# A change to a kernel

A Trainium2 kernel in raw Bass. Each change is traced through the code before it is run; then its result is given, and at the end why.

## The inputs

From the reference program:

~~~python
D_MODEL = 2048
BATCH = 1
SEQ = 256
DEPTH = 1
CHUNK = 64
PLE_DIM = 256
DN_HEADS = 16
DN_HEAD_DIM = 128
DN_WIDTH = DN_HEADS * DN_HEAD_DIM
SHORT_CONV = 4
CONV_CH = D_MODEL
CONV_KERNEL = 31
N_BRANCHES = 2
EPS = 1e-6
IN_SIZES = (3 * DN_WIDTH,
            DN_WIDTH,
            DN_HEADS,
            DN_HEADS,
            2 * CONV_CH,
            CONV_CH,
            N_BRANCHES * D_MODEL)
IN_COLS = sum(IN_SIZES)
N_HEADS = 16
QK_NOPE_DIM = 128
ROPE_DIM = 64
V_HEAD_DIM = 128
Q_LORA_RANK = 512
KV_LORA_RANK = 512
MLA_WIDTH = N_HEADS * V_HEAD_DIM
CONV_WIDTH = D_MODEL
CONV_K = 3
ROPE_THETA = 10000.0
RMS_EPS = 1e-6
BLOCK_Q = 128
IN_SPLIT = [
    Q_LORA_RANK,
    KV_LORA_RANK,
    ROPE_DIM,
    MLA_WIDTH,
    CONV_WIDTH,
    CONV_WIDTH,
    CONV_WIDTH,
    CONV_WIDTH,
    D_MODEL,
    D_MODEL,
]
IN_TOTAL = sum(IN_SPLIT)
_drawn_inputs = setup_inputs
def setup_inputs(seed=0):
    out = dict(first_inputs(seed))
    for name, value in second_inputs(seed + 1).items():
        if name != "x":
            out[name + "_2"] = value
    return out
def setup_inputs(seed=0):
    import zlib
    import numpy as np
    out = dict(_drawn_inputs(seed))
    spreads = {}
    factors = {'b_gate': 8.0,
     'b_dw': 2.892,
     'ln_b': 6.536,
     'pre_norm_g_2': 2.822,
     'q_a_norm_g_2': 8.0,
     'kv_a_norm_g_2': 8.0,
     'post_norm_g_2': 5.432}
    for name, (base, spread) in spreads.items():
        noise = np.random.default_rng([zlib.crc32(name.encode()), seed]).standard_normal(out[name].shape)
        drawn = base * np.exp(spread * noise) if base else spread * noise
        out[name] = __import__('jax').numpy.asarray(drawn.astype(out[name].dtype))
    for name, factor in factors.items():
        out[name] = (out[name] * factor).astype(out[name].dtype)
    return out
~~~

## The kernel

This version passes the check below. Parts that the changes do not touch are left out, as marked.

~~~python
from contextlib import ExitStack
import concourse.bass as bass
from concourse import mybir
ALU = mybir.AluOpType
ACT = mybir.ActivationFunctionType
AX = mybir.AxisListType
F32 = mybir.dt.float32
F32R = mybir.dt.float32r
I32 = mybir.dt.int32
P = 128
TOK = 256
TT = TOK // P
D = 2048
KT = D // P
NB = 512
NJ = D // NB
CT = NB // P
CHUNK_KT = 4
CHUNK = CHUNK_KT * NB
HALF = CHUNK // 2
RAW = 4
HL = 4
LEAD = 3
LO_CREDIT = 2 * RAW
# ... lines 25 to 27 left out
HEADS, DK = 16, 128
SEQ_CHUNK = 64
# ... lines 30 to 35 left out
SHORT = 4
# ... lines 37 to 64 left out
R_DW, R_BDW, R_LNG, R_LNB, R_GPRE, R_GPRE2, R_CW2, R_SC = 0, 31, 32, 33, 34, 35, 36, 40
N_ROWS = R_SC + 3 * SHORT
# ... lines 67 to 77 left out
SMALL_DECAYS, SMALL_MEAN, SMALL_RSTD, SMALL_P = range(1, 5)
ROW_SLOT = P // KT
SLOT_GAINS, SLOT_SC = R_LNG // ROW_SLOT, R_SC // ROW_SLOT
N_GAINS = R_CW2 + 3 - R_LNG
# ... lines 82 to 92 stand in the diff
        self.kn, self.hn, self.bn = len(halves), sum(n for n, _ in halves), blocks
def plan():
    full = (2, HALF)
    order = [
        ("GLU0", 1, [full] * 4, 1),
        ("BA", 1, [(1, KT * 2 * HEADS)], 0),
# ... lines 99 to 121 left out
        for _ in range(iters):
# ... lines 123 to 131 left out
        self.eng, self.sem, self.n = eng, sem, 0
    def inc(self, ins):
        ins.then_inc(self.sem, 1)
        self.n += 1
    def wait(self, lag=0):
# ... lines 137 to 150 left out
def build_layer(nc, t, out):
# ... lines 152 to 154 left out
    def sem(name):
        if name not in sems:
            sems[name] = ctx.enter_context(nc.semaphore(name))
        return sems[name]
    def sb(name, shape, dt=F32, stack=ctx):
        return stack.enter_context(nc.sbuf_tensor(name, shape, dt))
# ... lines 161 to 176 left out
    with ctx:
# ... lines 178 to 185 left out
        ones_mean = sb("ones_mean", [P, P])
        pc = sb("pc", [P, KT, N_ROWS])
        pc2 = sb("pc2", [P, N_ROWS2])
        lnh = sb("lnh", [P, KT, 2])
# ... lines 190 to 204 left out
        w_hi = sb("w_hi", [P, HL, HALF], F32R)
        w_lo = sb("w_lo", [P, HL, HALF], F32R)
# ... lines 207 to 209 left out
        with ExitStack() as st:
# ... lines 211 to 237 left out
            lnsq = s1("lnsq", [P, CT, TOK])
            lnt = s1("lnt", [P, CT, TOK])
            luh, lul = s1("luh", [P, CT, TOK], F32R), s1("lul", [P, CT, TOK], F32R)
            var = s1("var", [P, TT])
            rows = s1("rows", [P, TOK])
# ... lines 243 to 249 stand in the diff
            qtok, qd = s1("qtok", [P, TT, GH, DK]), s1("qd", [P, TT, GH, DK])
            ktok, kb = s1("ktok", [P, TT, GH, DK]), s1("kb", [P, TT, GH, DK])
# ... lines 252 to 268 left out
            gy = sb("gy", [P, TT, D], F32, st)
# ... lines 270 to 314 left out
        acc = ctx.enter_context(nc.psum_tensor("acc", [P, 2, TT, NB], F32))
        X = ctx.enter_context(nc.psum_tensor("aux", [P, 4, NB], F32))
        landed = [sem(f"raw_landed{i}") for i in range(RAW)]
        hi_ready, lo_ready, w_used = sem("hi_ready"), sem("lo_ready"), sem("w_used")
        acc_free = [sem("acc0_free"), sem("acc1_free")]
        def used(ph, hl, i=0):
            return HL + ph.h0 + hl + 1 + i * ph.hn
        def freed(ph, bl, i=0):
            return 2 * ((ph.b0 + bl) // 2) + 2 + i * ph.bn
        block = ctx.enter_context(nc.Block())
        @block.sync
        def _(sp):
            def load(ph, cl, src, i=0, shape=None):
                k = ph.k0 + cl
                if k >= RAW:
                    last = max(h for h, (c, _, _) in enumerate(HALVES) if c == k - RAW)
                    sp.wait_ge(lo_ready, LO_CREDIT + last + 1 + i * ph.hn)
                elif not isinstance(i, int):
                    sp.wait_ge(lo_ready, LO_CREDIT + 2 * (k - RAW) + 1 + i * ph.hn)
# ... lines 334 to 342 left out
            def rows(src):
                return src.rearrange("r (k c) -> (r k) c", c=P)
            def place(r, n):
                slot, at = divmod(r * KT, P)
                return crow[at:at + n * KT, slot]
            for r, name in ((R_GPRE, "g_pre"), (R_LNG, "ln_g"), (R_LNB, "ln_b")):
                sp.dma_start(place(r, 1), rows(t[name])).then_inc(sem("gains_rows_landed"), 16)
            sp.dma_start(place(R_GPRE2, 1), rows(t["pre_norm_g_2"].rearrange("(a n) -> a n", a=1))).then_inc(sem("gains_rows_landed"), 16)
            sp.dma_start(place(R_CW2, TAPS2), rows(t["conv_w_2"])).then_inc(sem("gains_rows_landed"), 16)
# ... lines 352 to 355 left out
            sp.dma_start(place(R_BDW, 1), rows(t["b_dw"])).then_inc(sem("rows_landed"), 16)
# ... lines 357 to 410 left out
        def _(pool):
# ... lines 412 to 471 left out
            def bias(i):
# ... lines 473 to 479 left out
            bias(0)
            c.restart()
            with pool.Fori(0, PH["GLU"].iters) as i:
                gates_out(i)
# ... lines 484 to 493 stand in the diff
            def inverse_norm(i, dst, src, n, post):
                pool.wait_ge(sem("qk_square"), i * 2 + (n + 1))
                c.step()
                c.link(g.tensor_scalar(dcol[:, dst], dcol[:, src], 0.25, EPS, ALU.mult, ALU.add))
                c.link(g.tensor_tensor(dcol[:, dst], dcol[:, dst], neg_half[:, 0:1].to_broadcast([P, TT, GH]), ALU.pow))
# ... lines 499 to 522 left out
            def delta_out(d):
                pool.wait_ge(sem("oT_lo"), 2 * (d + 1))
                for n, tile in ((0, oh), (1, ol)):
                    pool.dma_start(oT_dram[n, bass.ds(d, 1)].rearrange("a p n -> p (a n)"),
                                   tile[:].rearrange("p a b -> p (a b)")).then_inc(sem("oT_out"), 16)
                pool.wait_ge(sem("oT_out"), 32 * (d + 1))
            def reload(src, dst, ph, i, q):
# ... lines 530 to 540 stand in the diff
            c.link(g.memset(uwide[:], 0.0))
            pool.sem_inc(sem("zeros_ready"), 1)
            c.restart()
# ... lines 544 to 632 left out
        def _(act):
            c = Chain(act, sem("act_order"))
            A = nc.scalar.activation
            def split(h, i=0, hn=0, kn=0):
# ... lines 637 to 640 left out
                act.wait_ge(w_used, h + 1 + i * hn)
                nc.scalar.copy(w_hi[:, h % HL, 0:n], raw[:, k % RAW, x * HALF:x * HALF + n]).then_inc(hi_ready, 1)
            def ahead(ph, hl, i=0):
                split(ph.h0 + hl + LEAD, i, ph.hn, ph.kn)
            def sig(ins, name, value):
                ins.then_inc(sem(name), 1)
                act.wait_ge(sem(name), value)
# ... lines 648 to 650 left out
            def x_scaled(q):
                A(xt[:, 0, q * NB:(q + 1) * NB], xt[:, 0, q * NB:(q + 1) * NB], ACT.Copy, scale=stat[:, 2:3]).then_inc(sem("xn0_ready"), 1)
            def stationary_hi(dst, kt, bank, scale_col, tr_sem, tr_value, hi_sem, hi_value):
                act.wait_ge(tr_sem, tr_value)
                c.inc(A(dst[:, kt], X[:, bank, 0:TOK], ACT.Copy, scale=scale_col[0]))
                sig(A(dst[:, kt + 1], X[:, bank, TOK:2 * TOK], ACT.Copy, scale=scale_col[1]), hi_sem, hi_value)
# ... lines 657 to 675 left out
            def decays_exp():
                act.wait_ge(sem("small_done"), SMALL_DECAYS)
# ... lines 678 to 690 left out
            def half_tanh(dst, s, done, name=None, half=lambda n: 0.5):
                act.wait_ge(w_used, done)
                for n in range(TT):
                    ins = A(dst[:, n], acc[:, s, n], ACT.Tanh, scale=half(n))
                    if name is None:
                        ins.then_inc(acc_free[s], 1)
# ... lines 697 to 708 left out
            def gate_tanh(kind, tile, ph, bl, i, value):
                act.wait_ge(acc_free[kind], freed(ph, bl, i))
# ... lines 711 to 732 left out
            with act.Fori(0, ph.iters) as i:
                for hl in range(ph.hn):
                    ahead(ph, hl, i)
                    if hl == 3:
                        act.wait_ge(sem("conv_done"), i + 1)
# ... lines 738 to 742 left out
                    if hl == 24:
                        act.wait_ge(acc_free[1], freed(ph, -1, i))
# ... lines 745 to 747 left out
            for hl in range(ph.hn):
                ahead(ph, hl)
                if hl == 3:
                    act.wait_ge(sem("conv_done"), NJ)
# ... lines 752 to 759 left out
            def z_block(j):
                if j:
                    act.wait_ge(acc_free[1 - j % 2], freed(PH["ZB"], j - 1))
# ... lines 763 to 768 left out
            def z_steps(hl):
                if at_block(hl, 0) is not None:
                    z_block(at_block(hl, 0))
                if at_block(hl, 3) is not None:
                    szT_copy(at_block(hl, 3))
# ... lines 774 to 786 stand in the diff
                        if not first:
                            act.wait_ge(sem(("qT_tr", "kT_tr")[n]), i * 2)
                        c.inc(nc.scalar.copy(dst[:, 0].rearrange("p h d -> p (h d)"), X[:, 2]))
# ... lines 790 to 809 stand in the diff
                            act.wait_ge(sem("tok_tr"), i * 3 + n)
                        sig(A(cth[:].rearrange("p t n -> p (t n)"), cy[:].rearrange("p h n -> p (h n)"), ACT.Tanh, scale=0.5),
# ... lines 812 to 823 left out
            def bank_copies(dst, banks, tr, dv, name, per=2, at=0):
                for x in range(TT):
                    act.wait_ge(sem(tr), dv(per, at + x + 1))
                    sig(nc.scalar.copy(dst[:, x].rearrange("p h d -> p (h d)"), X[:, banks[x]]), name, dv(per, at + x + 1))
            def delta(hl, dv):
# ... lines 829 to 841 left out
                if hl in (18, 20, 22, 24):
                    n = (hl - 18) // 2
                    x, rows = n // 2, slice(n % 2 * SEQ_CHUNK, (n % 2 + 1) * SEQ_CHUNK)
# ... lines 845 to 856 left out
                if hl == 30:
                    act.wait_ge(sem("oT_tr"), dv(1, 1))
                    for q in range(2):
# ... lines 860 to 904 stand in the diff
            c.restart()
            with act.Fori(1, NJ) as i:
# ... lines 907 to 931 left out
            def evac_square(dst, ssq, scratch, ph, bl, i, scale=lambda x: 1.0):
                s = (ph.b0 + bl) % 2
                act.wait_ge(w_used, used(ph, 8 * bl + 7, i))
                for x in range(TT):
                    c.link(A(dst(x), acc[:, s, x], ACT.Copy, scale=scale(x)))
                for x in range(TT):
                    A(scratch(x), dst(x), ACT.Square, accum_out=ssq(x)).then_inc(acc_free[s], 1)
                act.wait_ge(acc_free[s], freed(ph, bl, i))
            act.wait_ge(sem("small_done"), SMALL_P)
# ... lines 941 to 953 left out
            for hl in range(ph.hn):
                ahead(ph, hl)
                if hl % 2:
                    act.wait_ge(w_used, used(ph, hl))
                    for s in range(2):
                        for x in range(TT):
                            nc.scalar.copy(e[:, x, (hl - 1 + s) * NB:(hl + s) * NB], acc[:, s, x]).then_inc(acc_free[s], 1)
            def stationary_block(dst, j, base, scale=lambda kt: 1.0):
                act.wait_ge(sem("op_tr"), base - OP_X1 + j + 1)
                bank0 = 2 * (j % 2)
                for q in range(2):
                    for a in range(2):
                        kt = CT * j + 2 * q + a
# ... lines 967 to 1021 left out
            def heads_evac(dst, bl, i, n=NB):
                act.wait_ge(w_used, used(ph, 2 * bl + 1, i))
                for x in range(TT):
                    nc.scalar.copy(dst(x), acc[:, bl % 2, x, 0:n]).then_inc(acc_free[bl % 2], 1)
# ... lines 1026 to 1029 left out
            with act.Fori(0, ph.iters) as i:
                for hl in range(ph.hn):
# ... lines 1032 to 1051 left out
                    if hl == 16:
                        act.wait_ge(w_used, used(ph, 15, i))
                        for x in range(TT):
                            A(cg[:, x], acc[:, 0, x], ACT.Copy, scale=rstd2(x)).then_inc(acc_free[0], 1)
# ... lines 1056 to 1110 left out
        def _(dve):
# ... lines 1112 to 1114 left out
            def sig(ins, name, value):
                ins.then_inc(sem(name), 1)
                dve.wait_ge(sem(name), value)
# ... lines 1118 to 1128 left out
            def rep(ap, n):
                return ap.unsqueeze(1).to_broadcast([P, n, ap.shape[1]])
# ... lines 1131 to 1135 left out
            def gated(dst, tanh, s, done, free):
                dve.wait_ge(w_used, done)
                for x in range(TT):
                    V.scalar_tensor_tensor(dst(x), tanh(x), 1.0, acc[:, s, x], ALU.add, ALU.mult).then_inc(acc_free[s], 1)
                dve.wait_ge(acc_free[s], free)
            dve.sem_inc(lo_ready, LO_CREDIT)
            c.inc(V.memset(upad[:, :, 0:TAPS - 1], 0.0))
            c.wait()
            dve.sem_inc(sem("conv_done"), 1)
# ... lines 1145 to 1202 left out
            def narrow_copy():
                dve.wait_ge(w_used, used(PH["BA"], 0))
# ... lines 1205 to 1230 left out
            def glu(ph, bl, i, sg_free, value):
                dve.wait_ge(acc_free[0], sg_free)
# ... lines 1233 to 1235 left out
            def gate_bias(kind, ph, bl, i, value):
                dve.wait_ge(sem("bias_landed"), 32 * value)
                dve.wait_ge(w_used, used(ph, 8 * bl + 7, i))
                for x in range(TT):
                    V.tensor_tensor((gtA, gtB)[kind][:, x], acc[:, kind, x], bgt[:, kind, :], ALU.add).then_inc(acc_free[kind], 1)
# ... lines 1241 to 1272 left out
            with dve.Fori(0, ph.iters) as i:
# ... lines 1274 to 1287 left out
                dve.sem_inc(sem("conv_done"), 1)
# ... lines 1289 to 1306 left out
            gate_bias(1, ph, 1, 0, NJ)
            ph = PH["ZB"]
# ... lines 1309 to 1323 stand in the diff
                    z_gate(at_block(hl, 1))
                conv_steps(steps, 16 + hl, 4, 44)
# ... lines 1326 to 1343 stand in the diff
                            c.wait(GH - 1)
                            win, w = cpad[:, h, k:k + TOK], wq4[:, n, h, k:k + 1]
# ... lines 1346 to 1352 left out
                    if hl == silu:
                        dve.wait_ge(sem("cth_ready"), i * 3 + (n + 1))
                        sig(V.scalar_tensor_tensor(flat(cth), flat(cth), 1.0, flat(cy), ALU.add, ALU.mult), "s_ready", i * 3 + (n + 1))
                    if hl == back + 2 and n < 2:
# ... lines 1357 to 1363 stand in the diff
                    dve.sem_inc(sem("kb_ready"), 1)
            def z_silu(ph, i):
                dve.wait_ge(sem("tanh_ready"), i + (TANH_Z + 1))
                gated(lambda x: sz[:, x].rearrange("p h d -> p (h d)"), lambda x: cth[:, x], 1, used(ph, 31, i), freed(ph, 3, i))
            def delta(hl, dv):
# ... lines 1369 to 1415 left out
                for n in range(NCH):
                    x, rows = n // 2, slice(n % 2 * SEQ_CHUNK, (n % 2 + 1) * SEQ_CHUNK)
# ... lines 1418 to 1439 left out
                if hl == 31:
                    for q in range(2):
                        dve.wait_ge(sem("oT_hi"), dv(2, q + 1))
                        sig(V.scalar_tensor_tensor(ol[:, 2 * q:2 * q + 2], X[:, q].rearrange("p (a b) -> p a b", a=2), pc2[:, R2_DN:R2_DN + 1],
                                                   oh[:, 2 * q:2 * q + 2].bitcast(F32), ALU.mult, ALU.subtract), "oT_lo", dv(2, q + 1))
            dve.wait_ge(sem("gate_out"), 32 * NJ)
# ... lines 1446 to 1476 stand in the diff
            c.restart()
            with dve.Fori(1, NJ) as i:
# ... lines 1479 to 1503 left out
            def merged_lo(hi, lo, j, base):
                for q in range(2):
                    dve.wait_ge(sem("m_hi"), 2 * (base + j) + q + 1)
                    kt = slice(CT * j + 2 * q, CT * j + 2 * q + 2)
# ... lines 1508 to 1519 left out
            def mix_gain(j):
                js = slice(j * NB, (j + 1) * NB)
                dve.wait_ge(acc_free[j % 2], freed(PH["MIX"], j))
# ... lines 1523 to 1533 left out
            dve.wait_ge(acc_free[1], freed(ph, NJ - 1))
# ... lines 1535 to 1555 left out
            def ple(j):
                js = slice(j * NB, (j + 1) * NB)
                dve.wait_ge(sem("tanh_ready"), TANH_PLE + j + 1)
                for x in range(TT):
                    V.scalar_tensor_tensor(e[:, x, js], pth[:, x], 1.0, e[:, x, js], ALU.add, ALU.mult).then_inc(acc_free[j % 2], 1)
                dve.wait_ge(acc_free[j % 2], freed(ph, j))
# ... lines 1562 to 1611 left out
            dve.wait_ge(w_used, used(PH["KR"], 0))
# ... lines 1613 to 1640 left out
            with dve.Fori(0, ph.iters) as i:
                for hl in range(ph.hn):
# ... lines 1643 to 1645 left out
                    if hl == 5:
                        dve.wait_ge(acc_free[1], freed(ph, 1, i))
# ... lines 1648 to 1670 left out
                    if hl == 24:
                        dve.wait_ge(acc_free[0], freed(ph, 4, i))
                        dve.wait_ge(w_used, used(ph, 23, i))
                        for x in range(TT):
                            V.scalar_tensor_tensor(cg[:, x], acc[:, 1, x], rstd2(x), cg[:, x], ALU.mult, ALU.mult).then_inc(acc_free[1], 1)
# ... lines 1676 to 1688 left out
                dve.wait_ge(w_used, used(ph, 39, i))
                for x in range(TT):
                    V.scalar_tensor_tensor(zs[:, x], acc[:, 1, x], rstd2_squared(x), zs[:, x], ALU.mult, ALU.mult).then_inc(acc_free[1], 1)
# ... lines 1692 to 1740 left out
            def out_gain(j):
                js = slice(j * NB, (j + 1) * NB)
                dve.wait_ge(acc_free[j % 2], freed(PH["OUT"], j))
# ... lines 1744 to 1753 left out
            dve.wait_ge(acc_free[1], freed(ph, NJ - 1))
# ... lines 1755 to 1763 left out
        def _(pe):
            T = nc.tensor
            r1, r2 = (r1h, r1l), (r2h, r2l)
            def gemm(ph, hl, i, ops, kt0, bl, start, stop, n=NB, off=0, kts=2):
                h, b = ph.h0 + hl, ph.b0 + bl
                s = b % 2
                pe.wait_ge(lo_ready, LO_CREDIT + h + 1 + i * ph.hn)
                if start and b >= 2:
                    pe.wait_ge(acc_free[s], 2 * (b // 2) + i * ph.bn)
                for k in range(kts):
                    at = slice(k * NB + off, k * NB + off + n)
                    for x in range(TT):
                        xs_ = slice(x * P, (x + 1) * P)
                        for m, (a, w) in enumerate(((ops[0], w_hi), (ops[0], w_lo), (ops[1], w_hi))):
                            ins = T.matmul(acc[:, s, x, 0:n], a[:, kt0 + k, xs_], w[:, h % HL, at],
                                           start=start and k == 0 and m == 0, stop=stop and k == kts - 1 and m == 2)
                ins.then_inc(w_used, 1)
# ... lines 1781 to 1786 stand in the diff
                    cols_ = slice(kt * n, (kt + 1) * n)
                    for m, (a, w) in enumerate(((ops[0], w_hi), (ops[0], w_lo), (ops[1], w_hi))):
                        ins = T.matmul(X[0:n, bank, 0:TOK], w[:, ph.h0 % HL, cols_], a[:, kt, :],
                                       start=kt == 0 and m == 0, stop=kt == KT - 1 and m == 2)
                ins.then_inc(w_used, 1)
# ... lines 1792 to 1795 left out
            def channels_first(src, bank):
                for a in range(CT):
                    for x in range(TT):
                        ins = T.transpose(X[:, bank + a // 2, (a % 2) * TOK + x * P:(a % 2) * TOK + (x + 1) * P],
                                          src(x, a), ident[:])
                return ins
            def cols(tile):
                return lambda x, a: tile[:, x, a * P:(a + 1) * P]
            pe.sem_inc(w_used, HL)
# ... lines 1805 to 1807 left out
            T.transpose(X[:, 3, 0:n], crow[0:n, SLOT_GAINS], ident[0:n, 0:n]).then_inc(sem("rows_tr"), 1)
# ... lines 1809 to 1819 left out
            def rows_transposed():
# ... lines 1821 to 1825 left out
                T.transpose(X[:, 1, P:P + n], crow[0:n, SLOT_SC + 1], ident[0:n, 0:n]).then_inc(sem("rows_tr"), 1)
            def log_decays():
                pe.wait_ge(sem("mask_ready"), MASK_TRI)
                pe.wait_ge(sem("prep_ready"), PREP_GLOG)
                for x in range(TT):
                    T.matmul(X[:, 3, 64 + x * HEADS:64 + (x + 1) * HEADS], tri_incl[:], glog[:, x], start=True, stop=True)
                    T.matmul(X[:, 3, 96 + x * HEADS:96 + (x + 1) * HEADS], same[:], glog[:, x], start=True, stop=True)
                    for n in range(2):
                        at = 128 + (2 * x + n) * HEADS
                        ins = T.matmul(X[:, 3, at:at + HEADS], half_ones[:, n, :], glog[:, x], start=True, stop=True)
                ins.then_inc(sem("small_done"), 1)
            def u_transposed(ph, i):
                pe.wait_ge(acc_free[1], freed(ph, -1, i))
                channels_first(cols(u), 0).then_inc(sem("uT_tr"), 1)
# ... lines 1840 to 1870 left out
            def z_transposed(j):
                pe.wait_ge(acc_free[j % 2], freed(PH["ZB"], j))
                channels_first(cols(sz0), 2).then_inc(sem("zT_tr"), 1)
            for hl in range(ph.hn):
# ... lines 1875 to 1893 stand in the diff
                        for x in range(TT):
                            for h in range(GH):
                                ins = T.transpose(X[:, 2 + x, h * DK:(h + 1) * DK], pf[:, h * TOK + x * P:h * TOK + (x + 1) * P], ident[:])
# ... lines 1897 to 1907 left out
            def per_head_tr(bank, src, name=None):
                for x, h in PAIRS:
                    ins = T.transpose(X[:, bank + x, h * P:(h + 1) * P], src[:, x, h], ident[:])
                    if name is not None and h == GH - 1:
                        ins.then_inc(sem(name), 1)
# ... lines 1913 to 1918 stand in the diff
                    per_head_tr(2, kb).then_inc(sem("kbT_tr"), 1)
                if hl == 1:
                    pe.wait_ge(sem("kT_ready"), dv(2, 2))
                    pe.wait_ge(sem("gm_ready"), dv(1, 1))
                    T.matmul(X[:, 0], strict_lo[:], gm[:].rearrange("p t h i -> p (t h i)"), start=True, stop=True).then_inc(sem("decay_done"), 1)
# ... lines 1924 to 1938 left out
                for l in range(LEVELS):
# ... lines 1940 to 1945 left out
                        per_chunk(0, rows_of(bf), rows_of(tinv)).then_inc(sem("lx_done"), 1)
                    if hl == 6 + 2 * l:
# ... lines 1948 to 1955 stand in the diff
                    pe.wait_ge(sem("inv_ready"), dv(LEVELS, LEVELS))
                    pe.wait_ge(sem("k_scaled"), dv(1, 1))
                    for x, h in PAIRS:
                        ins = T.matmul(X[:, x, h * P:(h + 1) * P], uwide[:, x, h], vb[:, x, h], start=True, stop=True)
# ... lines 1960 to 1965 left out
                for n in range(NCH):
                    x, rows = n // 2, slice(n % 2 * SEQ_CHUNK, (n % 2 + 1) * SEQ_CHUNK)
# ... lines 1968 to 1973 left out
                    if hl == 17 + 2 * n:
# ... lines 1975 to 1984 left out
                        if n < NCH - 1:
                            for h in range(GH):
                                ins = T.matmul(X[:, 0, hs[h]], ke[rows, x, h], us[rows, x, h], start=True, stop=True)
                            ins.then_inc(sem("scan_done"), 1)
                if hl == 29:
# ... lines 1990 to 2007 stand in the diff
                    ins.then_inc(sem("small_done"), 1)
                own(ph, hl, 0)
# ... lines 2010 to 2016 stand in the diff
                        pe.wait_ge(sem("uw_ready"), dv(4, 4))
                    if hl == 25:
# ... lines 2019 to 2028 left out
            def merged_tr(tile, j, base):
                pe.wait_ge(sem("m_ready"), base + j + 1)
                channels_first(cols(tile), 0).then_inc(sem("m_tr"), 1)
# ... lines 2032 to 2042 left out
            ins.then_inc(sem("small_done"), 1)
# ... lines 2044 to 2052 left out
            for hl in range(ph.hn):
                n, kt = divmod(hl, 2)
                pe.wait_ge(lo_ready, LO_CREDIT + ph.h0 + hl + 1)
                for s in range(2):
                    if kt == 0:
                        pe.wait_ge(acc_free[s], 2 * ((ph.b0 + 2 * n + s) // 2))
# ... lines 2059 to 2062 left out
                ins.then_inc(w_used, 1)
            def operand_tr(tile, base, j):
# ... lines 2065 to 2067 left out
                channels_first(lambda x, a: tile[:, x, j * NB + a * P:j * NB + (a + 1) * P], 2 * (j % 2)).then_inc(sem("op_tr"), 1)
# ... lines 2069 to 2088 left out
            for hl in range(ph.hn):
# ... lines 2090 to 2098 left out
                if hl == 3:
                    pe.wait_ge(sem("op_ready"), OP_LAT - OP_X1 + 1)
                    channels_first(cols(qa_t), 0).then_inc(sem("op_tr"), 1)
            pe.wait_ge(sem("op_ready"), OP_LAT - OP_X1 + 2)
            pe.wait_ge(sem("krT_ready"), 1)
            channels_first(cols(kva_t), 2).then_inc(sem("op_tr"), 1)
# ... lines 2105 to 2107 left out
            with pe.Fori(0, ph.iters) as i:
                for hl in range(ph.hn):
                    if hl < 8:
                        bl, q = divmod(hl, 2)
# ... lines 2112 to 2116 left out
                    if hl == 5:
                        pe.wait_ge(acc_free[0], freed(ph, 0, i))
                        pe.wait_ge(acc_free[1], freed(ph, 1, i))
# ... lines 2120 to 2129 left out
                    if hl == 9:
                        pe.wait_ge(acc_free[0], freed(ph, 2, i))
                        pe.wait_ge(acc_free[1], freed(ph, 3, i))
# ... lines 2133 to 2161 left out
                    if hl == 25:
                        pe.wait_ge(acc_free[1], freed(ph, 5, i))
                        channels_first(cols(cg), 0).then_inc(sem("u2_tr"), 1)
                    if hl == 39:
                        pe.wait_ge(acc_free[1], freed(ph, 7, i))
                        channels_first(cols(zs), 2).then_inc(sem("bz_tr"), 1)
# ... lines 2168 to 2215 left out
~~~

## The check

Each version is built for the chip and then run in the instruction-level simulator with its race detector on. The run must end, and the outputs must be finite and agree with the reference within bounds. A version can fail by a data race, a semaphore race, a deadlock, NaN or inf, wrong values, a read of memory that it has not written, or a refusal by the build. The simulator fills memory that was never written with NaN and refuses most reads of bytes that still belong to an earlier tile. The race detector takes semaphore waits and drains, with what follows from them, as order. Queue order serves between TensorE's matmuls and transposes, except in the row-tile case below; on another engine it does not order a compute instruction's write after an earlier compute instruction's read, whatever the distance. It also counts as data races, when nothing orders them, two engines on one PSUM bank and 32-partition quadrant, reads included; two matmuls from different row tiles of one tiling mode into one bank and quadrant; and two Pool instructions in which different Q7 cores both read or both write the same 16 partitions, the cores being counted from each operand's start partition. A wait on an engine's compute instruction covers its earlier compute instructions. Most reads of SBUF or PSUM bytes last written under another tensor's name are refused, padding included.

## Change 1, to the kernel above

~~~diff
--- before.py
+++ after.py
@@ -82,11 +82,8 @@
 SLOTS = SLOT_SC + 2
 AT_ROWS2 = N_ROWS % ROW_SLOT * KT
 R2_QA, R2_KV, R2_DN, N_ROWS2 = 0, 4, 8, 9
-OWN = ((8, 9, 10, (11, 14), 15, 16), (16, 18, 19, (20, 22), 23, 24), (24, 25, 26, (27, 29), 30, 31))
-OWN_BANKS = (2, 2, 0)
-LN_MEAN = 29
-LN_NORM = (6, 7, 8, 9)
-LN_VALUE, LN_SILU, LN_SPLIT = (7, 12, 17, 22), (11, 16, 21, 26), (13, 18, 23, 28)
+OWN = ((8, (10, 13), 14, 16), (16, (18, 21), 22, 23), (24, (25, 28), 29, 30))
+LN_TANH, LN_SILU, LN_HI, LN_LO = (12, 16, 20, 24), (13, 17, 21, 25), (14, 18, 22, 26), (15, 19, 23, 27)
 class Phase:
     def __init__(self, k0, h0, b0, iters, halves, blocks):
         self.k0, self.h0, self.b0, self.iters = k0, h0, b0, iters
@@ -243,7 +240,7 @@
             rdiag = s1("rdiag", [P, TT, P])
         with ExitStack() as st:
             s1 = lambda n, shape, dt=F32: sb(n, shape, dt, st)
-            praw = s1("praw", [P, TT, NB])
+            s1("pad_own", [P, TT, NB])
             cpad = s1("cpad", [P, GH, SHORT - 1 + TOK])
             cy = s1("cy", [P, GH, TOK])
             cth = s1("cth", [P, TT, NB])
@@ -484,10 +481,36 @@
                 pool.wait_ge(sem("gate_out"), 32 * i + 32)
                 bias(i + 1)
             gates_out(3)
+            q4 = lambda q: y[:, CT * q:CT * (q + 1)]
+            row4 = rows[:].unsqueeze(1).to_broadcast([P, CT, TOK])
+            pool.wait_ge(sem("rows_ready"), 1)
+            pool.wait_ge(sem("conv_done"), NJ + 1)
+            for q in range(NJ):
+                g.tensor_tensor(q4(q), q4(q), row4, ALU.subtract).then_inc(sem("ln_centered"), 1)
             rsqrt(var[:], var[:], 1.0, sem("square_ready"), SQ_LN)
-            def ln_out(q):
+            def ln_value(q):
+                if q:
+                    pool.wait_ge(sem("ln_silu"), q)
+                for a in range(CT):
+                    kt = CT * q + a
+                    ins = g.tensor_scalar(lnsq[:, a], y[:, kt], pc[:, kt, R_LNG:R_LNG + 1], pc[:, kt, R_LNB:R_LNB + 1], ALU.mult, ALU.add)
+                    if a < CT - 1:
+                        c.inc(ins)
+                    else:
+                        ins.then_inc(sem("ln_value"), 1)
+            pool.wait_ge(sem("rows_ready"), 2)
+            pool.wait_ge(sem("ln_centered"), NJ)
+            for q in range(NJ):
+                g.tensor_tensor(q4(q), q4(q), row4, ALU.mult).then_inc(sem("ln_norm"), 1)
+                if q == 0:
+                    pool.wait_ge(sem("ln_norm"), 1)
+                    ln_value(0)
+            pool.wait_ge(sem("ln_norm"), NJ)
+            for q in range(NJ):
                 pool.wait_ge(sem("ln_silu"), q + 1)
                 g.tensor_tensor(lnt[:], lnt[:], szT[:, CT * q:CT * (q + 1)], ALU.mult).then_inc(sem("ln_out"), 1)
+                if q < NJ - 1:
+                    ln_value(q + 1)
                 pool.wait_ge(sem("ln_lo"), q + 1)
                 for n, tile in ((0, luh), (1, lul)):
                     pool.dma_start(uT_dram[n, q], tile[:].rearrange("p a b -> p (a b)")).then_inc(sem("uT_out"), 16)
@@ -530,11 +553,7 @@
                 pool.wait_ge(w_used, used(ph, ph.hn - 7 + 2 * q, i))
                 for n, r in enumerate(dst):
                     pool.dma_start(r[:, CT * q:CT * (q + 1), :].rearrange("p a b -> p (a b)"), src[n, q]).then_inc(sem(f"operand_landed{q}"), 16)
-            ln_out(0)
-            ln_out(1)
             columns_q(0)
-            ln_out(2)
-            ln_out(3)
             columns_k(0, True)
             pool.wait_ge(sem("uT_out"), 32 * NJ)
             c.inc(g.memset(qkT[:], 0.0))
@@ -774,13 +793,10 @@
             for hl in range(ph.hn):
                 ahead(ph, hl)
                 z_steps(hl)
-                if hl == LN_MEAN + 1:
-                    act.wait_ge(sem("small_done"), SMALL_MEAN)
-                    sig(nc.scalar.copy(rows[:], X[:, 0, 0:TOK]), "rows_ready", 1)
             def z_steps_end(hl):
                 z_steps(PH["ZB"].hn + hl)
             def own(ph, hl, i, first):
-                for n, (evac, _, pad, (_, conv_end), silu, back) in enumerate(OWN):
+                for n, (evac, (conv, conv_end), silu, back) in enumerate(OWN):
                     if hl == back + 1 and n < 2:
                         dst = (qtok, ktok)[n]
                         act.wait_ge(sem("tok_tr"), i * 3 + (n + 1))
@@ -790,20 +806,13 @@
                         sig(nc.scalar.copy(dst[:, 1].rearrange("p h d -> p (h d)"), X[:, 3]), "tok_ready", i * 2 + (n + 1))
                         sig(A(cy[:].rearrange("p h n -> p (h n)"), dst[:].rearrange("p t h d -> p (t h d)"), ACT.Square),
                             "qk_sq", i * 2 + (n + 1))
-                for n, (evac, _, pad, (_, conv_end), silu, back) in enumerate(OWN):
+                for n, (evac, (conv, conv_end), silu, back) in enumerate(OWN):
                     if hl == evac:
-                        if n or not first:
-                            act.wait_ge(sem("ch_tr"), i * 3 + n)
                         act.wait_ge(w_used, used(ph, 8 * n + 7, i))
-                        for x in range(TT):
-                            nc.scalar.copy(praw[:, x], acc[:, n % 2, x]).then_inc(acc_free[n % 2], 1)
-                    if hl == pad:
-                        act.wait_ge(sem("ch_tr"), i * 3 + (n + 1))
                         act.wait_ge(sem("conv4_done"), i * 3 + (n + 1))
-                        b = OWN_BANKS[n]
-                        c.inc(nc.scalar.copy(cpad[:, 0:2, SHORT - 1:], X[:, b].rearrange("p (a b) -> p a b", a=2)))
-                        sig(nc.scalar.copy(cpad[:, 2:4, SHORT - 1:], X[:, b + 1].rearrange("p (a b) -> p a b", a=2)),
-                            "cpad_ready", i * 3 + (n + 1))
+                        for q in range(2):
+                            nc.scalar.copy(cpad[:, 2 * q:2 * q + 2, SHORT - 1:],
+                                           acc[:, n % 2, q].rearrange("p (a b) -> p a b", a=2)).then_inc(acc_free[n % 2], 1)
                     if hl == silu:
                         act.wait_ge(sem("conv4_done"), i * 3 + (n + 2))
                         if n or not first:
@@ -860,45 +869,43 @@
                         sig(A(oh[:, 2 * q:2 * q + 2], X[:, q].rearrange("p (a b) -> p a b", a=2), ACT.Copy, scale=pc2[:, R2_DN:R2_DN + 1]),
                             "oT_hi", dv(2, q + 1))
             ph = PH["QKVZ"]
-            def ln_value(q, n):
-                if n == 0:
-                    act.wait_ge(sem("ln_norm"), q + 1)
-                    if q:
-                        act.wait_ge(sem("ln_silu"), q)
-                if n == 2 and q:
+            def ln_values(q):
+                act.wait_ge(sem("ln_norm"), q + 1)
+                if q:
                     act.wait_ge(sem("ln_lo"), q)
-                for a in (2 * n % CT, 2 * n % CT + 1):
+                for a in range(CT):
                     kt = CT * q + a
-                    if n < 2:
-                        ins = A(lnsq[:, a], y[:, kt], ACT.Identity, scale=pc[:, kt, R_LNG:R_LNG + 1], bias=pc[:, kt, R_LNB:R_LNB + 1])
+                    ins = A(lnt[:, a], y[:, kt], ACT.Tanh, scale=lnh[:, kt, 0:1], bias=lnh[:, kt, 1:2])
+                    if a < CT - 1:
+                        c.inc(ins)
                     else:
-                        ins = A(lnt[:, a], y[:, kt], ACT.Tanh, scale=lnh[:, kt, 0:1], bias=lnh[:, kt, 1:2])
-                    ins.then_inc(sem("ln_value"), 1)
-            def ln_square(q, tile):
-                act.wait_ge(sem("ln_centered"), q + 1)
-                if q >= 2:
-                    act.wait_ge(sem("ln_sq_used"), q - 1)
-                sig(A(tile[:].rearrange("p a b -> p (a b)"), y[:, CT * q:CT * (q + 1)].rearrange("p a b -> p (a b)"), ACT.Square), "ln_sq", q + 1)
+                        ins.then_inc(sem("ln_value"), 1)
             for hl in range(ph.hn):
                 ahead(ph, hl)
                 if hl < 4:
                     z_steps_end(hl)
                 own(ph, hl, 0, True)
-                if hl < 2:
-                    ln_square(2 * hl, lnsq)
-                    ln_square(2 * hl + 1, lnt)
-                if hl == 5:
+                if hl == 2:
+                    act.wait_ge(sem("small_done"), SMALL_MEAN)
+                    sig(nc.scalar.copy(rows[:], X[:, 0, 0:TOK]), "rows_ready", 1)
+                if hl == 11:
                     act.wait_ge(sem("small_done"), SMALL_RSTD)
+                    act.wait_ge(sem("ln_centered"), NJ)
                     sig(nc.scalar.copy(rows[:], X[:, 1, 0:TOK]), "rows_ready", 2)
-                if hl in LN_SPLIT:
-                    q = LN_SPLIT.index(hl)
+                if 4 <= hl < 4 + NJ:
+                    q = hl - 4
+                    act.wait_ge(sem("ln_centered"), q + 1)
+                    if q:
+                        act.wait_ge(sem("ln_sq_used"), q)
+                    sig(A(lnsq[:].rearrange("p a b -> p (a b)"), y[:, CT * q:CT * (q + 1)].rearrange("p a b -> p (a b)"), ACT.Square), "ln_sq", q + 1)
+                if hl in LN_TANH:
+                    ln_values(LN_TANH.index(hl))
+                if hl in LN_HI:
+                    q = LN_HI.index(hl)
                     act.wait_ge(sem("ln_out"), q + 1)
                     if q:
                         act.wait_ge(sem("uT_out"), 32 * q)
                     sig(nc.scalar.copy(luh[:].rearrange("p a b -> p (a b)"), lnt[:].rearrange("p a b -> p (a b)")), "ln_hi", q + 1)
-                for q, at in enumerate(LN_VALUE):
-                    if at <= hl < at + 4:
-                        ln_value(q, hl - at)
             values(0)
             z_tanh(ph, 0)
             act.wait_ge(sem("uT_out"), 32 * NJ)
@@ -1309,15 +1316,6 @@
             def z_gate(j):
                 dve.wait_ge(sem("tanh_ready"), TANH_ZB + j + 1)
                 gated(lambda x: sz0[:, x], lambda x: th0[:, x], j % 2, used(PH["ZB"], 8 * j + 7), freed(PH["ZB"], j))
-            q4 = lambda tile, q: tile[:, CT * q:CT * (q + 1)]
-            row4 = rep(rows[:], CT)
-            def ln_centered(q):
-                dve.wait_ge(sem("rows_ready"), 1)
-                V.tensor_tensor(q4(y, q), q4(y, q), row4, ALU.subtract).then_inc(sem("ln_centered"), 1)
-            def ln_norm(q):
-                dve.wait_ge(sem("rows_ready"), 2)
-                dve.wait_ge(sem("ln_centered"), NJ)
-                V.tensor_tensor(q4(y, q), q4(y, q), row4, ALU.mult).then_inc(sem("ln_norm"), 1)
             for hl in range(ph.hn):
                 ahead(ph, hl)
                 if at_block(hl, 1) is not None:
@@ -1326,18 +1324,15 @@
                 if 16 + hl == 44:
                     c.wait()
                     dve.sem_inc(sem("conv_done"), 1)
-                if hl == LN_MEAN + 2:
-                    ln_centered(0)
-                    ln_centered(1)
             c.restart()
             ph = PH["QKVZ"]
             def own(ph, hl, i):
                 if hl == 0:
                     for n in range(3):
                         c.link(V.tensor_copy(wq4[:, n], pc[:, bass.ds(i * GH, GH), R_SC + n:N_ROWS:3]))
-                for n, (_, _, _, (conv, conv_end), silu, back) in enumerate(OWN):
+                for n, (_, (conv, conv_end), silu, back) in enumerate(OWN):
                     if hl == conv:
-                        dve.wait_ge(sem("cpad_ready"), i * 3 + (n + 1))
+                        dve.wait_ge(acc_free[n % 2], freed(ph, n, i))
                     if conv <= hl <= conv_end:
                         steps, m = [(k, h) for k in range(SHORT) for h in range(GH)], conv_end - conv + 1
                         for k, h in steps[16 * (hl - conv) // m:16 * (hl - conv + 1) // m]:
@@ -1357,7 +1352,7 @@
                         dve.wait_ge(sem("qk_sq"), i * 2 + (n + 1))
                         sig(V.tensor_reduce(col(8 + n), cy[:].rearrange("p a n -> p (a n)").rearrange("p (m d) -> p m d", d=DK), AX.X, ALU.add),
                             "qk_square", i * 2 + (n + 1))
-                if hl == 31:
+                if hl == 30:
                     dve.wait_ge(sem("cols_ready"), i + 1)
                     c.link(V.tensor_tensor(th(ktok), th(ktok), over(col(2), DK), ALU.mult))
                     c.link(V.tensor_tensor(th(kb), th(ktok), over(col(3), DK), ALU.mult))
@@ -1446,31 +1441,27 @@
             dve.wait_ge(sem("mask_ready"), MASK_LVL)
             c.link(V.memset(cpad[:, :, 0:SHORT - 1], 0.0))
             dve.sem_inc(sem("conv4_done"), 1)
+            q4 = lambda tile, q: tile[:, CT * q:CT * (q + 1)]
             for hl in range(ph.hn):
                 ahead(ph, hl)
-                if hl == 0:
-                    ln_centered(2)
-                    ln_centered(3)
                 if hl == 1:
                     z_gate(NJ - 1)
                 own(ph, hl, 0)
-                if hl == 2:
+                if hl == 8:
                     dve.wait_ge(sem("ln_sq_used"), NJ)
                     sig(V.tensor_copy(var[:], X[:, 0:TT, 0]), "square_ready", SQ_LN)
-                if hl == 4:
+                if hl == 9:
                     dve.wait_ge(sem("rstd_ready"), RSTD_LN)
                     for x in range(TT):
                         c.inc(V.tensor_scalar(rdiag[:, x], ident[:], var[:, x:x + 1], float(D), ALU.mult, ALU.mult))
                     c.wait()
                     dve.sem_inc(sem("rdiag_ready"), 1)
-                if hl in LN_NORM:
-                    ln_norm(LN_NORM.index(hl))
                 if hl in LN_SILU:
                     q = LN_SILU.index(hl)
-                    dve.wait_ge(sem("ln_value"), 2 * CT * (q + 1))
+                    dve.wait_ge(sem("ln_value"), 2 * (q + 1))
                     sig(V.scalar_tensor_tensor(lnt[:], lnt[:], 1.0, lnsq[:], ALU.add, ALU.mult), "ln_silu", q + 1)
-                if hl in LN_SPLIT:
-                    q = LN_SPLIT.index(hl)
+                if hl in LN_LO:
+                    q = LN_LO.index(hl)
                     dve.wait_ge(sem("ln_hi"), q + 1)
                     sig(V.tensor_tensor(lul[:], lnt[:], luh[:].bitcast(F32), ALU.subtract), "ln_lo", q + 1)
             z_silu(ph, 0)
@@ -1781,6 +1772,25 @@
             def model_half(ph, hl, i, ops, hl0=0, bl0=0):
                 bl, q = divmod(hl - hl0, 8)
                 gemm(ph, hl, i, ops, 2 * q, bl0 + bl, q == 0, q == 7)
+            def channel_half(ph, hl, i, ops):
+                bl, q = divmod(hl, 8)
+                h, b = ph.h0 + hl, ph.b0 + bl
+                s = b % 2
+                pe.wait_ge(lo_ready, LO_CREDIT + h + 1 + i * ph.hn)
+                if q == 0:
+                    pe.wait_ge(acc_free[s], 2 * (b // 2) + i * ph.bn)
+                for k in range(2):
+                    for a in range(CT):
+                        at = slice(k * NB + a * P, k * NB + (a + 1) * P)
+                        for m, (r, w) in enumerate(((ops[0], w_hi), (ops[1], w_hi), (ops[0], w_lo))):
+                            ins = T.matmul(acc[:, s, a // 2, a % 2 * TOK:(a % 2 + 1) * TOK], w[:, h % HL, at], r[:, 2 * q + k],
+                                           start=q == 0 and k == 0 and m == 0 and a % 2 == 0, stop=q == 7 and k == 1 and m == 2 and a % 2 == 1)
+                ins.then_inc(w_used, 1)
+            def heads_half(ph, hl, i, ops):
+                if hl < 8 * 3:
+                    channel_half(ph, hl, i, ops)
+                else:
+                    model_half(ph, hl, i, ops)
             def narrow(ph, ops, n, bank):
                 pe.wait_ge(lo_ready, LO_CREDIT + ph.h0 + 1)
                 for kt in range(KT):
@@ -1875,19 +1885,9 @@
                 model_half(ph, hl, 0, r1)
                 if at_block(hl, 2) is not None:
                     z_transposed(at_block(hl, 2))
-                if hl == LN_MEAN:
-                    pe.wait_ge(sem("conv_done"), NJ + 1)
-                    for kt in range(KT):
-                        ins = T.matmul(X[:, 0, 0:TOK], ones_mean[:], y[:, kt], start=kt == 0, stop=kt == KT - 1)
-                    ins.then_inc(sem("small_done"), 1)
             ph = PH["QKVZ"]
             def own(ph, hl, i):
-                for n, (_, to_channels, _, _, _, back) in enumerate(OWN):
-                    if hl == to_channels:
-                        pe.wait_ge(acc_free[n % 2], freed(ph, n, i))
-                        if n == 1:
-                            pe.wait_ge(sem("tok_ready"), i * 2 + 1)
-                        channels_first(cols(praw), OWN_BANKS[n]).then_inc(sem("ch_tr"), 1)
+                for n, (_, _, _, back) in enumerate(OWN):
                     if hl == back:
                         pe.wait_ge(sem("s_ready"), i * 3 + (n + 1))
                         pf = cth[:].rearrange("p a b -> p (a b)")
@@ -1913,6 +1913,8 @@
                 return ins
             def delta(hl, dv, i=None):
                 if hl == 0:
+                    if dv(2, 0):
+                        pe.wait_ge(sem("oT_lo"), dv(2, 0))
                     pe.wait_ge(sem("kb_ready"), dv(1, 1))
                     per_head_tr(0, ktok, "kT_tr")
                     pe.wait_ge(sem("vb_ready"), dv(1, 1))
@@ -1948,8 +1950,6 @@
                         pe.wait_ge(sem("xs_ready"), dv(LEVELS, l + 1))
                         ins = per_chunk(0, rows_of(xs), rows_of(uinv))
                         if l < LEVELS - 1:
-                            if hl == 10 and i is not None:
-                                pe.wait_ge(sem("cpad_ready"), i * 3 + 1)
                             ins = per_chunk(2, rows_of(uinv), rows_of(xs))
                         ins.then_inc(sem("ly_done"), 1)
                 if hl == 15:
@@ -1990,18 +1990,23 @@
                     pe.wait_ge(sem("o_gated"), dv(1, 1))
                     channels_first(lambda x, a: otok[:, x, a], 0).then_inc(sem("oT_tr"), 1)
             for hl in range(ph.hn):
-                model_half(ph, hl, 0, r1)
+                heads_half(ph, hl, 0, r1)
                 if hl == 2:
                     z_transposed(NJ - 1)
-                if hl < 2:
-                    for q, tile in ((2 * hl, lnsq), (2 * hl + 1, lnt)):
-                        pe.wait_ge(sem("ln_sq"), q + 1)
-                        for x in range(TT):
-                            for a in range(CT):
-                                ins = T.matmul(X[:, x, 0:1], tile[:, a, x * P:(x + 1) * P], ones_mean[:, 0:1],
-                                               start=q == 0 and a == 0, stop=q == NJ - 1 and a == CT - 1)
-                        ins.then_inc(sem("ln_sq_used"), 1)
-                if hl == 4:
+                if hl == 1:
+                    pe.wait_ge(sem("conv_done"), NJ + 1)
+                    for kt in range(KT):
+                        ins = T.matmul(X[:, 0, 0:TOK], ones_mean[:], y[:, kt], start=kt == 0, stop=kt == KT - 1)
+                    ins.then_inc(sem("small_done"), 1)
+                if 4 <= hl < 4 + NJ:
+                    q = hl - 4
+                    pe.wait_ge(sem("ln_sq"), q + 1)
+                    for x in range(TT):
+                        for a in range(CT):
+                            ins = T.matmul(X[:, x, 0:1], lnsq[:, a, x * P:(x + 1) * P], ones_mean[:, 0:1],
+                                           start=q == 0 and a == 0, stop=q == NJ - 1 and a == CT - 1)
+                    ins.then_inc(sem("ln_sq_used"), 1)
+                if hl == 10:
                     pe.wait_ge(sem("rdiag_ready"), 1)
                     for x in range(TT):
                         ins = T.matmul(X[:, 1, x * P:(x + 1) * P], ones_mean[:], rdiag[:, x], start=True, stop=True)
@@ -2010,7 +2015,7 @@
             for i in range(1, NJ):
                 dv = lambda per, n: (i - 1) * per + n
                 for hl in range(ph.hn):
-                    model_half(ph, hl, i, r1)
+                    heads_half(ph, hl, i, r1)
                     if hl == 9:
                         pe.wait_ge(sem("inv_ready"), dv(LEVELS, 2))
                     if hl == 16:
~~~

### Trace

1. Hunks in order.
   - Constants: `OWN` becomes `(evac, (conv, conv_end), silu, back)`. `LN_*` are re-timed and `OWN_BANKS` goes.
   - SBUF: `praw` becomes an unused `pad_own` of the same shape.
   - Pool: takes over centering and normalizing `y` and the affine value into `lnsq`. All four `ln_out` trips now precede `columns_q(0)`.
   - Act: the ZB mean copy moves to QKVZ hl 2. `own` evacuates `acc` straight into `cpad`. Tanh goes to `lnt`, squares to `lnsq` only, and the `rows` rstd copy moves to hl 11.
   - DVE: centering and normalizing go. Conv waits on `acc_free`, the kb step moves to hl 30, and the var and rdiag steps move to hl 8 and 9.
   - PE: adds `channel_half` and `heads_half`. The mean moves to hl 1, squares to hl 4..7, rstd to hl 10. `channels_first(praw)` and three waits go, and an `oT_lo` wait is added.

2. `channel_half`, bank by bank. The output `acc[:, s, a // 2, a % 2 * TOK:...]` is 256 fp32, half a 2 KiB bank. At q=0, k=0, a=0, m=0 `start` clears the bank bits and overwrites columns 0..255. At a=1 there is no start. Does it add to stale data? The Trainium skill's PSUM page says a `first_mm` clears the bits of the whole bank over the written quadrants, and a later matmul without it overwrites where the bit is clear. Columns 256..511 are therefore overwritten at a=1, m=0, then accumulated. a=2 starts the other bank. Every later trip (q=3, say, or q=7, k=1) adds. The three products are the same hi/lo terms as `gemm`, and the operand form (`w` stationary, `r` moving, 256 columns) matches `narrow`. Channel a*128+p lands in half a%2 of bank a//2, which `cpad[:, 2q:2q+2]` reads as heads 2q and 2q+1. The layout closes.

3. Evacuation counts. Two copies per block increment `acc_free[n % 2]`, matching `freed`'s +2 per block of a slot. With 4 blocks per iteration, each slot gains 4, equal to `ph.bn`. PE's reuse wait `2*(b//2)+i*bn` reads the same scale. DVE conv waits `freed(ph, n, i)`, so both copies have landed.
   WAR on `cpad`: Act waits `conv4_done >= i*3+n+1`. For n=0, i=0 that is 1, from the memset; for n=1 it is 2, after conv 0 ends at hl 13. Closed.

4. `cy` now has tight timing: conv 1 starts at hl 18, and the reduction of n=0 is at `back + 2` = 18. Does conv overwrite Act's squares? The loop takes n=0 first. Its reduction waits `qk_sq` and its `sig` waits `qk_square`; only then does n=1 conv begin. n=1/n=2 meet at hl 25 in the same order. Act's square at hl 17 or 24 waits `tok_tr`, which follows `s_ready`, so DVE's read of `cy` is over. Closed by loop order.

5. X banks 2 and 3 lost the `tok_ready` wait. PE writes them for n=1 at hl 23 after `s_ready` 2. That follows `cth_ready` from Act hl 22, which on Act follows the `sig` on `tok_ready` at hl 17. n=2 at hl 30 follows Act hl 29 and hence hl 24. The removed `cpad_ready` wait guarded only Act's read of transposed `praw`, which is gone. The hl 9 and 16 waits on `inv_ready` and `uw_ready` remain before hl 16's transposes.

6. The kb step at hl 30 signals before DVE's `oT_lo` at hl 31. Could delta's first transposes overwrite X banks 0 and 1 early? The new wait `oT_lo >= dv(2, 0)` gives 2 at i=2 and 4 at i=3. For i=1 it is 0 and skipped, since no earlier delta exists. `oT_lo` follows `oT_hi`, so both readers are covered. PE's loop is Python `range`, so the `if` tests an integer.

7. Mean and squares. PE hl 1 waits `conv_done` NJ+1, reads all `y`, then raises `small_done`. Act copies X bank 0 at hl 2 and raises `rows_ready` 1. Pool writes `y` after that, so PE's reads are complete. For q=0..3 Act squares into `lnsq` after `ln_centered` q+1, and from q=1 after `ln_sq_used` q. PE's square matmuls into bank 0 follow `ln_sq`, after Act's mean copy. DVE reads banks 0 and 1 at hl 8 after `ln_sq_used` 4. Pool takes the rsqrt, DVE builds `rdiag` at hl 9, and PE writes bank 1 at hl 10. Act's second `rows` write at hl 11 waits `ln_centered` NJ, so Pool's reads have ended.

8. Could that chain hang? Act hl 11 waits on PE hl 10, which waits on DVE hl 9, then Pool's rsqrt, DVE hl 8, PE hl 7 and Act hl 7. Each is earlier in its queue. PE hl 10 needs weight halves split three trips ahead. Then Act hl 12 needs `ln_norm` 1, DVE 13 silu, Pool `ln_out`, Act 14 hi, DVE 15 lo, Act 16. The last trip is 24, 25, 26, 27. Pool then does `columns_q` and `columns_k`; DVE waits `cols_ready` only at hl 30. No cycle among the printed waits; the Pool loop's order for later i is left out.

9. `ln_value` is raised by two engines. Can DVE's wait for 2 be met by two Pool increments? Pool's `ln_value(q+1)` follows `ln_silu` q+1, and Act's next follows `ln_lo` q+1. Before silu q the total is at most 2(q+1), so both contributions are needed. `lnsq` rewriting follows DVE's read; `lnt` rewriting follows `ln_lo`, hence `ln_hi` and `ln_out`. `luh` waits `uT_out` 32q, and `lul` follows through `ln_hi`.

10. Pool hazards. `ln_norm` waits all of `ln_centered`; `ln_value(0)` waits `ln_norm` 1, later ones NJ. All operands are SBUF and start at partition 0, so the Q7 cores keep their own partitions. The GPSIMD page's warning about another core's fresh output does not bite. `rsqrt(var)` precedes use. First writers of `rows`, `y` and `lnsq` all precede the reads. The value is y*g+b, as Act's Identity gave.

11. Aliasing between the two stacks: `rows` and `rdiag` live longer now. They sit after `lnsq`..`lul`, which in the passing timing were live beside `praw`, `cpad`, `cy` and `cth`. A `cth` over `rows` would have put `cy` over those live tiles, so that overlap is excluded. `pad_own` keeps every offset and the space total.

12. No fault follows from the printed lines. The riskiest new access is delta's write to X bank 0 now that kb readiness comes earlier, closed by `pe.wait_ge(sem("oT_lo"), dv(2, 0))`. Next is the shared `ln_value`, closed by `ln_silu` and `ln_lo`. The forecast is a pass, with the left-out Pool and delta lines as the remaining risk.

Verdict before the run: it passes the check (chance of passing: 80 in 100).

### Result

The version passed the check. It also gave the right result on a Trainium2 chip.

## Why change 1 passed

A near version failed with a data race:

~~~text
RaceCondition: Single-core race (core 0)
WRITE(gy) without proper synchronization with prior op READ(qtok) which is DVE instruction #1316, but this WRITE is only synchronized with DVE instructions through #1314.
Prior Instruction I-6063 : DVE TensorScalarPtr wait:S[w_used]>=317 out=[dt.float32@gy_set+1024:[[4096, 128], [1, 512]]] in=[dt.float32@qtok_set:[[1024, 128], [1, 512]], 1, dt.float32@acc_set:[[2048, 128], [1, 512]]] op0=AluOpType.add reverse0=False op1=AluOpType.mult reverse1=False apply_transpose=False is_tensor_scalar_addr=False is_scalar_tensor_tensor=True is_tensor_tensor_scan=False negate_second_output=False  update:S[acc0_free]++1
[cut]
~~~

From that version to this one:

~~~diff
--- before.py
+++ after.py
@@ -241,4 +241,5 @@
         with ExitStack() as st:
             s1 = lambda n, shape, dt=F32: sb(n, shape, dt, st)
+            s1("pad_own", [P, TT, NB])
             cpad = s1("cpad", [P, GH, SHORT - 1 + TOK])
             cy = s1("cy", [P, GH, TOK])
~~~

`praw` was dead, but its bytes set the offsets behind it. The place that could most easily break is kept right by `s1("pad_own", [P, TT, NB])`, 2·512·4 = 4,096 bytes per partition, the size of `praw`.

With the pad, the printed tiles before `qtok` total 4,096 + 4,144 + 4,096 + 4,096 = 16,432 bytes; without it, 12,336. `gy` is 2·2048·4 = 16,384 bytes. If `gy` starts at the same base (lines left out, so likely), the pad leaves at least 48 bytes between `gy` and `qtok`. Without it, `qtok` lies over `gy` from about byte 12,336.

That fits the message. The DVE op I-6063 reads 512 elements of `qtok` (about bytes 12,336 to 14,384 without the pad) and writes `gy+1024`, the first token tile. Its twin for the second tile would write `gy+3072`, bytes 12,288 to 14,336, over that read. The racing writer is cut from the message; this twin is likely it.

The rule comes from the check and the message: DVE queue order does not order a write after an earlier read, and the write is synchronized only through #1314, not #1316. In the kernel before the change, `praw` held the same offset. The version also gave the right result on the chip; no chip run of the near version is shown.

The trace in hindsight. Step 11 came closest: "`pad_own` keeps every offset and the space total" is the fact that matters, but it was tied to `rows` and `cth`, never to `gy` over `qtok`. Step 12 ranked bank 0 and `ln_value` as the main risks and left the pad out. Step 11 inferred the layout, since lines of both stacks are left out; step 8 left the Pool loop's order for later trips open, and step 12 kept the left-out Pool and delta lines as a risk. The passing run settles these doubts for the check.

To carry over. When a change removes a tile from a stack whose bytes other tiles reuse, add up the offsets of the tiles behind it and compare them with the tiles of the later stack, even if the removed tile is unused.
